# A change to a kernel

A Trainium2 kernel in raw Bass for eight cores. Each change is traced through the code before it is run; then its result is given, and at the end why.

## The inputs

From the reference program:

~~~python
D_MODEL = 1024
BATCH = 8
SEQ = 8192
DEPTH = 1
DEC_BATCH = 16
DEC_SEQ = 32
PAST_LEN = 2048
CHUNK = 64
SGU_CHUNK = 128
N_SGU_HEADS = 4
SGU_WIDTH = D_MODEL // 2
SGU_HEAD_DIM = SGU_WIDTH // N_SGU_HEADS
N_CONV_GROUPS = 4
CONV_WIDTH = D_MODEL // 2
CONV_K = 3
MIX_WIDTH = SGU_WIDTH + CONV_WIDTH
IN_PROJ = 2 * SGU_WIDTH + 3 * CONV_WIDTH
N_MEM = 256
N_MEM_HEADS = 4
MEM_HEAD_DIM = D_MODEL // N_MEM_HEADS
D_FF = -(-8 * D_MODEL // (3 * 256)) * 256
ALPHA = (2.0 * DEPTH) ** 0.25
BETA = (8.0 * DEPTH) ** -0.25
LN_EPS = 1e-5
kernel_name = 'hybrid_sgu_shortconv_memxattn_step'
def setup_inputs(seed: int = 0) -> dict:
    key = jax.random.key(seed)
    ks = iter(jax.random.split(key, 40))
    nrm = lambda shape, scale: jax.random.normal(next(ks), shape, jnp.float32) * scale
    gain = lambda shape: 1.0 + nrm(shape, 0.01)
    L = DEPTH
    return {
        'x_prompt': nrm((BATCH, SEQ, D_MODEL), 1.0),
        'x_sample': nrm((DEC_BATCH, DEC_SEQ, D_MODEL), 1.0),
        'cache_mem_k': nrm((L, DEC_BATCH, N_MEM, N_MEM_HEADS, MEM_HEAD_DIM), 1.0),
        'cache_mem_v': nrm((L, DEC_BATCH, N_MEM, N_MEM_HEADS, MEM_HEAD_DIM), BETA),
        'state_conv': nrm((L, DEC_BATCH, CONV_K - 1, CONV_WIDTH), 1.0),
        'mem_prompt': nrm((BATCH, N_MEM, D_MODEL), 1.0),
        'w_in': nrm((L, D_MODEL, IN_PROJ), D_MODEL ** -0.5),
        'sgu_ln_g': gain((L, N_SGU_HEADS, SGU_HEAD_DIM)),
        'sgu_ln_b': nrm((L, N_SGU_HEADS, SGU_HEAD_DIM), 0.01),
        'w_s': nrm((L, N_SGU_HEADS, SGU_CHUNK, SGU_CHUNK), SGU_CHUNK ** -0.5),
        'b_s': gain((L, N_SGU_HEADS, SGU_CHUNK)),
        'w_conv': nrm((L, CONV_K, CONV_WIDTH), CONV_K ** -0.5),
        'w_out': nrm((L, MIX_WIDTH, D_MODEL), BETA * MIX_WIDTH ** -0.5),
        'ln_mix_g': gain((L, D_MODEL)),
        'ln_mix_b': nrm((L, D_MODEL), 0.01),
        'w_q': nrm((L, D_MODEL, D_MODEL), D_MODEL ** -0.5),
        'w_mem_k': nrm((L, D_MODEL, D_MODEL), D_MODEL ** -0.5),
        'w_mem_v': nrm((L, D_MODEL, D_MODEL), BETA * D_MODEL ** -0.5),
        'w_mem_o': nrm((L, D_MODEL, D_MODEL), BETA * D_MODEL ** -0.5),
        'ln_mem_g': gain((L, D_MODEL)),
        'ln_mem_b': nrm((L, D_MODEL), 0.01),
        'w_gate': nrm((L, D_MODEL, D_FF), D_MODEL ** -0.5),
        'w_up': nrm((L, D_MODEL, D_FF), D_MODEL ** -0.5),
        'w_down': nrm((L, D_FF, D_MODEL), BETA * D_FF ** -0.5),
        'ln_ffn_g': gain((L, D_MODEL)),
        'ln_ffn_b': nrm((L, D_MODEL), 0.01),
    }
~~~

## The kernel

This version passes the check below. Parts that the changes do not touch are left out, as marked.

~~~python
import contextlib
import numpy as np
import concourse.bass as bass
import concourse.mybir as mybir
from concourse.bass_utils import run_bass_kernel_spmd
F32 = mybir.dt.float32
BF16 = mybir.dt.bfloat16
FP16 = mybir.dt.float16
AF = mybir.ActivationFunctionType
ALU = mybir.AluOpType
AX = mybir.AxisListType
D = 1024
# ... lines 13 to 15 left out
NCORES = 8
# ... lines 17 to 47 left out
        self.dma = stream is not None
# ... lines 49 to 51 left out
        self.size = size
# ... lines 53 to 60 left out
class Sched:
# ... lines 62 to 71 left out
    def op(self, eng, fn, cost, key, reads=(), writes=(), dwrites=(), dma=None, size=0):
# ... lines 73 to 89 left out
        if dma is not None and dma in self.stream_last:
# ... lines 91 to 234 left out
    def emit(self, final_wait_eng="sync"):
# ... lines 236 to 266 left out
        with contextlib.ExitStack() as st:
            sems = {e: st.enter_context(nc.semaphore("s_" + e)) for e in COMPUTE}
            dsems = {s: st.enter_context(nc.semaphore("d_" + s)) for s in self.stream_cnt}
# ... lines 270 to 297 left out
def c_dve(n, psum=False):
    return ((146 if psum else 64) + n) / 960.0 + (0.0 if psum else 0.08)
def c_act(n, ptrs=0):
    return 0.162 + n * 0.000844 + 0.093 * ptrs
def c_pool(n):
    return 0.25 + 0.0021 * n
def c_pe(n, k=1):
    return k * max(0.058, 0.00042 * n)
def build(NT):
# ... lines 307 to 310 left out
    def din(name, shape, dt=F32):
        return nc.dram_tensor(name, shape, dt, kind="ExternalInput").ap()
    def dout(name, shape, dt=F32):
        return nc.dram_tensor(name, shape, dt, kind="ExternalOutput").ap()
# ... lines 315 to 330 left out
    w_mo = din("w_mem_o", [D, D])
# ... lines 332 to 338 left out
    mk_o = dout("mem_k_prompt", [256, D])
    mv_o = dout("mem_v_prompt", [256, D])
# ... lines 341 to 349 left out
    midx = {n: i for i, n in enumerate(mnames)}
    wscM = nc.dram_tensor("wscM", [len(mnames), 128, 2048], BF16, kind="Internal").ap()
# ... lines 352 to 354 left out
    with contextlib.ExitStack() as st:
        def T(name, shape, dt):
            return st.enter_context(nc.sbuf_tensor(name, shape, dt))
        RM = 5
        RF = 4
        mring = [T("mring%d" % i, [128, 2048], BF16) for i in range(RM)]
        fring = [T("fring%d" % i, [128, 2048], FP16) for i in range(RF)]
        stg = T("stg", [128, 3840], F32)
        xres = [T("xres%d" % i, [128, 4, D], F32) for i in range(2)]
        xT = T("xT", [128, 8, 512], BF16)
        mixT = T("mixT", [128, 8, 512], BF16)
# ... lines 366 to 368 left out
        x2T = T("x2T", [128, 8, 512], FP16)
# ... lines 370 to 372 left out
        vb = T("vb", [128, 4, 512], BF16)
        xin = T("xin", [128, 512], F32)
        acc = T("acc", [128, 512], F32)
        tb = T("tb", [128, 512], F32)
# ... lines 377 to 388 left out
        identb = T("identb", [128, 128], BF16)
        identh = T("identh", [128, 128], FP16)
# ... lines 391 to 408 left out
        S = Sched(nc, 8)
        B = {}
        def buf(name):
            if name not in B:
                B[name] = Buf(name)
            return B[name]
        def bufs(*names):
            return [buf(n) for n in names]
        def alias(new, old):
            ops = []
            for o in old:
                ops.extend(o.writers)
                ops.extend(o.readers)
                ops.extend(o.prev)
            for n in new:
                n.readers.extend(ops)
        KEY = [0.0]
        SPAN = [0.0, 1.0, 0.0, 1.0]
        def span(base, length, total):
            SPAN[0], SPAN[1], SPAN[2], SPAN[3] = base, length, 0.0, total
            KEY[0] = base
        def op(eng, fn, cost, reads=(), writes=(), dwrites=(), dma=None, size=0, dk=0.0):
            if eng == "tensor":
                SPAN[2] += cost
                KEY[0] = SPAN[0] + SPAN[1] * min(1.0, SPAN[2] / SPAN[3])
            return S.op(eng, fn, cost, KEY[0] + dk, reads, writes, dwrites, dma, size)
        def ld(fn, reads, writes, stream, size, dk=-0.04, dwrites=()):
            return op("sync", fn, 0.07, reads, writes, dwrites, stream, size, dk)
        nleases = {"F": 0, "M": 0}
        def lease(kind):
            nleases[kind] += 1
            return Lease(kind, nleases[kind] - 1)
        def bk(L):
            return banks[L.bank]
# ... lines 443 to 459 left out
        def gl(fn, writes, stream, size=1000):
# ... lines 461 to 478 left out
        L = lease("M")
# ... lines 480 to 483 left out
        L = lease("M")
# ... lines 485 to 490 left out
        L = lease("M")
# ... lines 492 to 500 left out
        L = lease("M")
        def f(e, L=L):
            for h in range(4):
                e.matmul(bk(L)[:, h * 128:(h + 1) * 128], lhsT=cx[0][:, h * 128:(h + 1) * 128], rhs=tb[:, h * 128:(h + 1) * 128],
                         start=(h == 0), stop=False, skip_group_check=True)
            return e.matmul(bk(L)[:, :], lhsT=sg[1][0:1, 0:128], rhs=sg[0][0:1, :], start=False, stop=True, skip_group_check=True)
        op("tensor", f, 2.0, reads=bufs("cx0", "tb", "sg0", "sg1"), writes=[L])
        op("vector", lambda e, L=L: e.tensor_copy(out=Bsb[:].rearrange("p h i -> p (h i)"), in_=bk(L)[:]), 0.7, reads=[L], writes=bufs("Bsb"))
        L = lease("M")
        def f(e, L=L):
            for h in range(4):
                e.matmul(bk(L)[:, h * 64:(h + 1) * 64], lhsT=cx[0][0:64, h * 128:(h + 1) * 128], rhs=acc[0:64, h * 64:(h + 1) * 64],
                         start=(h == 0), stop=False, skip_group_check=True)
            return e.matmul(bk(L)[:, 0:256], lhsT=sg[1][0:1, 0:128], rhs=sg[1][0:1, 128:384], start=False, stop=True, skip_group_check=True)
        op("tensor", f, 2.0, reads=bufs("cx0", "acc", "sg1", "sg1x"), writes=[L])
        op("vector", lambda e, L=L: e.tensor_copy(out=Bss[:].rearrange("p h i -> p (h i)"), in_=bk(L)[:, 0:256]), 0.5, reads=[L], writes=bufs("Bss"))
        alias(bufs("cxh0"), bufs("cx0"))
        alias(bufs("cxh1"), bufs("cx1"))
        sctr = [0]
        cctr = [0]
        stg_slots = [(stg[:, 0:1024], bufs("in0")), (stg[:, 1024:2048], bufs("in1"))]
        for i in range(3):
            stg_slots.append((snaps[i][:], bufs("sn%d" % (2 * i), "sn%d" % (2 * i + 1))))
        def stage(src, a):
            i = sctr[0] % 5
            sctr[0] += 1
            ap, bl = stg_slots[i]
            view = ap[:, 0:a * src.shape[2]].rearrange("p (a n) -> p a n", a=a)
            ld(lambda e: e.dma_start(out=view, in_=src), (), bl, "sl%d" % i, a * src.shape[2] * 512)
            return view, bl
        def cast(dst, src, reads, dwrites, n=1024, scale=None):
            cctr[0] += 1
            if cctr[0] % 2 or scale is not None:
                sc = 1.0 if scale is None else scale
                op("scalar", lambda e: e.activation(out=dst, in_=src, func=AF.Copy, scale=sc), c_act(n), reads=reads, dwrites=dwrites)
            else:
                op("vector", lambda e: e.tensor_copy(out=dst, in_=src), c_dve(n), reads=reads, dwrites=dwrites)
        def krows(w, r0, nk, c0, n):
            return w[r0:r0 + nk * 128, c0:c0 + n].rearrange("(k p) n -> p k n", p=128)
        msrc = {}
        for k in range(2):
            msrc["v%d" % k] = [krows(w_in, k * 512 + j * 256, 2, 512, 512) for j in range(2)]
            for n in range(2):
                for nm, w in (("o", w_out), ("mk", w_mk), ("mv", w_mv), ("q", w_q)):
                    msrc["%s%d%d" % (nm, n, k)] = [krows(w, k * 512 + j * 256, 2, n * 512, 512) for j in range(2)]
        for m in range(4):
# ... lines 547 to 558 stand in the diff
                for j in range(2):
# ... lines 560 to 573 stand in the diff
            nb = src.shape[1] // 128
            def f(e):
                v = bk(L)[:].bitcast(dt)
                for c in range(nb):
                    r = e.transpose(v[:, c * SP:(c + 1) * SP], src[:, c * 128:(c + 1) * 128], idt[0:SP, 0:SP])
                return r
            op("tensor", f, nb * 0.056, reads=(sbuf_ if isinstance(sbuf_, list) else [sbuf_]) + [ib], writes=[L])
# ... lines 581 to 583 left out
        def nx16():
            i = xctr[0] % NX16
            xctr[0] += 1
            return x16[i], buf("x16_%d" % i)
        hflat = hT[:].rearrange("p k t -> p (k t)").bitcast(BF16)
        xflat = Xb[:].rearrange("p k t -> p (k t)").bitcast(BF16)
        x2flat = x2T[:].rearrange("p k t -> p (k t)").bitcast(BF16)
        memT = Tb[:].rearrange("p a k t -> p (a k t)").bitcast(BF16)[:, 0:2048].rearrange("p (k t) -> p k t", k=8)
        KT = x2flat[:, 0:2048].rearrange("p (k t) -> p k t", k=8)
        VT = x2flat[:, 2048:4096].rearrange("p (k t) -> p k t", k=8)
        WqT = hflat[:, 0:8192].rearrange("p (k t) -> p k t", k=8)
        pc = [hflat[:, 8192:10240], xflat[:, 0:2048]]
# ... lines 596 to 609 stand in the diff
                            v = bk(L)[:].bitcast(BF16)
                            for d2 in range(2):
                                for r in range(4):
                                    d = dp * 2 + d2
                                    x = e.transpose(v[:, (d2 * 4 + r) * 128:(d2 * 4 + r + 1) * 128],
                                                    t[:, r * 512 + d * 128:r * 512 + (d + 1) * 128], identb[:])
                            return x
                        op("tensor", f, 0.5, reads=[b, buf("identb")], writes=[L])
                        op("scalar", lambda e, L=L, dh=dh, dp=dp, rh=rh: e.activation(
# ... lines 619 to 636 stand in the diff
                for r in range(4):
                    L = lease("M")
                    def f(e, L=L, r=r):
                        if w == 0:
                            for hh in range(2):
                                for dc in range(2):
                                    x = e.matmul(bk(L)[:, hh * 256:(hh + 1) * 256],
                                                 lhsT=WqT[:, (n * 2 + hh) * 2 + dc, (kh * 4 + r) * 128:(kh * 4 + r + 1) * 128],
                                                 rhs=KT[:, (n * 2 + hh) * 2 + dc, :], start=(hh == 0 and dc == 0), stop=(dc == 1),
                                                 skip_group_check=True)
                        else:
                            h = kh * 2 + r // 2
                            mc = r % 2
# ... lines 650 to 653 left out
                    op("tensor", f, 0.43, reads=bufs(*(("WqT", "KT0", "KT1") if w == 0 else ("wmo", "VT0", "VT1"))), writes=[L])
                    cctr[0] += 1
                    dstp = pc[pi][:, r * 512:(r + 1) * 512]
                    if cctr[0] % 2:
                        op("scalar", lambda e, L=L, dstp=dstp: e.activation(out=dstp, in_=bk(L)[:], func=AF.Copy), c_act(512),
                           reads=[L], dwrites=bufs("pc%d" % pi))
                    else:
# ... lines 661 to 690 stand in the diff
                        ap, b = fold(w, n, kh)
                        nme = "%s%d%d" % ("ag"[w], n, kh)
                        ld(lambda e, ap=ap, nme=nme: e.dma_start(out=wscM[midx[nme]], in_=ap), [b], bufs("W" + nme),
                           "pc%d" % ((pctr[0] - 1) % 2), 524288)
# ... lines 695 to 722 stand in the diff
            alias([buf(n) for n in hbufs()], bufs("WqT", "pc0"))
            alias([buf("X_%d" % p) for p in range(6)], bufs("pc1"))
            alias([buf("x2_%d_%d" % (k, s)) for k in range(2) for s in range(4)], bufs("KT0", "KT1", "VT0", "VT1"))
            alias(bufs("T1", "T2", "T4"), bufs("memT0", "memT1"))
            alias([buf("fr%d" % i) for i in range(RF)], bufs("wmo"))
# ... lines 728 to 743 left out
        def fload(src, names):
            ap, nm = fslot()
# ... lines 746 to 748 left out
            dst = ap[:, 0:n]
            if len(src.shape) == 3:
                dst = dst.rearrange("p (a n) -> p a n", a=src.shape[1])
            ld(lambda e: e.dma_start(out=dst, in_=src), bufs(*names), bufs(nm), nm, n * 256)
            return ap, buf(nm)
        def ffirst(units, n, dram, name):
            ap, nm = fslot()
            for src, a, dst, scale in units:
                v, bl = stage(src, a)
# ... lines 758 to 760 left out
        def gpiece(p, F, kh, first):
# ... lines 762 to 768 left out
            for mat, w in ((0, w_gate), (1, w_up)):
                src = krows(w, kh * 512, 4, F * 1408 + p * 256, n)
# ... lines 771 to 773 left out
        def dpiece(kh, nh, cg, first):
# ... lines 775 to 781 left out
            for c in range(0, nk, 2):
                a = min(2, nk - c)
                src = krows(w_down, (kh * 11 + cg * 4 + c) * 128, a, nh * 512, 512)
# ... lines 785 to 787 left out
        def sum_unit(kind, a, b, key):
# ... lines 789 to 806 left out
            def tt(d, x, y, o, rd, wr):
                op("vector", lambda e: e.tensor_tensor(out=v[:, d, :], in0=v[:, x, :], in1=v[:, y, :], op=o), 0.45, reads=rd, writes=wr)
            b0, b1, b2, b3 = [buf("su%d_%d" % (i, q)) for q in range(4)]
# ... lines 810 to 824 left out
        def ctx(pos):
            c = Ctx()
            c.smp, c.SP, c.ns, c.last = False, 128, 4, pos == NPOS - 1
            c.xr, c.xrn = xres[pos % 2], "xr%d" % (pos % 2)
            c.xT, c.xTn, c.mixT, c.mxn, c.vb, c.vbn, c.x2T, c.x2n = xT, "xT", mixT, "mx", vb, "vb", x2T, "x2"
# ... lines 830 to 837 stand in the diff
        CS.xT, CS.xTn = m3[:, 0:512].rearrange("p (k t) -> p k t", k=8), "xTS"
        CS.mixT, CS.mxn = m3[:, 512:1024].rearrange("p (k t) -> p k t", k=8), "mxS"
        PTs = [CS.mixT, m3[:, 1024:1536].rearrange("p (k t) -> p k t", k=8)]
        CS.vb, CS.vbn = m3[:, 1536:2048].rearrange("p (s d) -> p s d", s=1), "vbS"
        m4 = mring[4][:].bitcast(FP16)
        CS.x2T, CS.x2n = m4[:, 0:512].rearrange("p (k t) -> p k t", k=8), "x2S"
        hS = m4[:, 512:1920].rearrange("p (k t) -> p k t", k=22)
        DS = Bss[:].rearrange("p h i -> p (h i)").bitcast(FP16)[:, 0:256].rearrange("p (k t) -> p k t", k=4)
        CS.rows = xs
        CS.col = 4
        def xrb(c, s):
            return bufs("%s_%d_0" % (c.xrn, s), "%s_%d_1" % (c.xrn, s))
        def ln_stats(li, c, s, n):
# ... lines 851 to 857 stand in the diff
            m = mvl[li]
            bm, br, bn = bufs("mvl%d_%d" % (li, i), "rsl%d_%d" % (li, i), "nml%d_%d" % (li, i))
            op("vector", lambda e: e.bn_aggr(out=m[0:SP, i, 0:2], in_=stl[li][0:SP, i, :]), 0.2, reads=bufs("stl%d_%d" % (li, i)), writes=[bm])
            op("vector", lambda e: e.tensor_scalar(out=m[0:SP, i, 2:3], in0=m[0:SP, i, 1:2], scalar1=EPS, scalar2=None, op0=ALU.add), 0.16,
               reads=[bm], writes=[br])
            op("gpsimd", lambda e: e.tensor_tensor(out=m[0:SP, i, 3:4], in0=m[0:SP, i, 2:3], in1=mhalf[0:SP, 0:1], op=ALU.pow), 1.2,
               reads=[br, buf("mhalf")], writes=[br])
            if li < 2:
                op("vector", lambda e: e.scalar_tensor_tensor(out=xv, in0=xv, scalar=m[0:SP, i, 0:1], in1=lng[li][0:SP, :],
                                                              op0=ALU.subtract, op1=ALU.mult), 1.4,
                   reads=bx + [bm] + bufs("lng%d" % li), writes=bx)
# ... lines 869 to 881 stand in the diff
            op("scalar", lambda e: e.activation(out=xv, in_=xv, func=AF.Identity, scale=m[0:SP, i, 3:4], bias=m[0:SP, i, 4:5]),
               c_act(1024, 2), reads=bx + [br, bn], writes=bx)
            op("gpsimd", lambda e: e.tensor_tensor(out=xv, in0=xv, in1=lng[li][0:SP, :], op=ALU.mult), c_pool(1024),
               reads=bx + bufs("lng%d" % li), writes=bx)
            op("gpsimd", lambda e: e.tensor_tensor(out=xv, in0=xv, in1=lnb[li][0:SP, :], op=ALU.add), c_pool(1024),
               reads=bx + bufs("lnb%d" % li), writes=bx)
        def resid_ln(L, c, s, n, li):
            x = c.xr[0:c.SP, s, n * 512:(n + 1) * 512]
            bx = bufs("%s_%d_%d" % (c.xrn, s, n))
# ... lines 891 to 893 left out
        def proj(names, c, s, n, li):
            L = lease("M")
            SP = c.SP
            for j, (t, b) in enumerate(names):
                def f(e, t=t, j=j):
                    for k in range(4):
                        r = e.matmul(bk(L)[0:SP, :], lhsT=c.mixT[:, j * 4 + k, s * SP:(s + 1) * SP], rhs=t[:, k * 512:(k + 1) * 512],
                                     start=(j == 0 and k == 0), stop=(j == 1 and k == 3))
                    return r
# ... lines 903 to 905 left out
        def softmax(L, SP, mask, dst, db):
# ... lines 907 to 922 left out
            tr8(P[0:SP, :], bp, SP, identb, buf("identb"), dst, db, "M", BF16)
        def front(c):
            smp, SP, ns = c.smp, c.SP, c.ns
            subs = range(ns)
            Tn = SP * ns
            for s in subs:
# ... lines 929 to 939 stand in the diff
                   xrb(c, s), "%s_%d" % (c.xrn, s), 524288, dk=0.2)
            def xb(s):
                return bufs("%s_%d" % (c.xTn, s))
            xall = [buf("%s_%d" % (c.xTn, s)) for s in subs]
            pv = yield ["v0", "v1"]
            for s in subs:
                L = lease("M")
                for j in range(2):
                    def f(e, L=L, s=s, j=j):
                        for k in range(4):
                            r = e.matmul(bk(L)[0:SP, :], lhsT=c.xT[:, j * 4 + k, s * SP:(s + 1) * SP], rhs=pv[j][0][:, k * 512:(k + 1) * 512],
                                         start=(j == 0 and k == 0), stop=(j == 1 and k == 3))
                        return r
# ... lines 953 to 966 left out
                def f(e, L=L, s=s, R4=R4, out=None):
                    for h in range(4):
                        hs = slice(h * 128, (h + 1) * 128)
                        r = e.activation(out=c.vb[0:SP, s, hs] if out is None else out[0:SP, hs], in_=bk(L)[0:SP, hs], func=AF.Identity,
                                         scale=R4[0:SP, 1, h:h + 1], bias=R4[0:SP, 2, h:h + 1])
                    return r
# ... lines 973 to 989 left out
                    def f(e, L=L, j=j):
                        for k in range(j * 4, j * 4 + 4):
                            r = e.matmul(bk(L)[:, 0:Tn], lhsT=tm[:, k * 256 + off:k * 256 + off + 128], rhs=c.xT[:, k, 0:Tn],
                                         start=(k == 0), stop=(k == 7))
                        return r
# ... lines 995 to 1022 left out
                def f(e, L=L, m=m):
                    for s in subs:
                        r = e.matmul(bk(L)[:, s * SP:(s + 1) * SP], lhsT=c.vb[0:SP, s, m * 128:(m + 1) * 128], rhs=WT[0:SP, m, :],
                                     start=(s == 0), stop=True, skip_group_check=True)
                    return r
# ... lines 1028 to 1038 left out
            if smp or c.last:
                nr = 4 if smp else 2
                src = halo_s if smp else halo_p
                L = lease("M")
                op("tensor", lambda e, L=L: [e.transpose(bk(L)[0:nr, m * 128:(m + 1) * 128], src[:, m, 0:nr], identf[:]) for m in range(4)][-1],
                   0.5, reads=[buf(("halos%d" if smp else "halo%d") % m) for m in range(4)] + bufs("identf"), writes=[L])
                op("scalar", lambda e, L=L: e.activation(out=xin[0:nr, :], in_=bk(L)[0:nr, :], func=AF.Copy), c_act(512), reads=[L], writes=bufs("xin"))
                ld(lambda e: e.dma_start(out=cvs_o if smp else cvp_o, in_=xin[0:nr, :]), bufs("xin"), (), "ocv", 4096)
            for n in range(2):
                po = yield ["o%d0" % n, "o%d1" % n]
# ... lines 1049 to 1055 stand in the diff
                got = [mload(n) for n in want[0]]
                assert all(w == want[0] for w in want)
                want = [next_or_none(g, got) for g in gens]
        def next_or_none(g, got):
            try:
                return g.send(got)
# ... lines 1062 to 1067 stand in the diff
                    L = lease("M")
                    for j in range(2):
                        def f(e, L=L, s=s, j=j, pa=pa):
                            for k in range(4):
                                r = e.matmul(bk(L)[:, :], lhsT=c.xT[:, j * 4 + k, s * 128:(s + 1) * 128], rhs=pa[j][0][:, k * 512:(k + 1) * 512],
                                             start=(j == 0 and k == 0), stop=(j == 1 and k == 3))
                            return r
# ... lines 1075 to 1080 stand in the diff
                    proj(pg, c, s, n, 1)
                    if n == 1:
                        ln_tail(1, c, s)
        def finish(c, s, dst):
            ln_tail(2, c, s)
            ld(lambda e: e.dma_start(out=dst, in_=c.xr[0:c.SP, s, :]), xrb(c, s), (), "y%s_%d" % (c.xrn, s), 524288, dk=0.5)
# ... lines 1087 to 1100 left out
        def ffn(c):
# ... lines 1102 to 1139 left out
                        def f(e, L=L, ft=ft, base=base, ks=ks, ms=ms, mat=mat, R=R, fresh=fresh, nf=nf):
                            for fi in range(nf):
                                for k in range(4):
                                    o = base + k * ks + mat * ms + fi * 128
                                    r = e.matmul(bk(L)[:, fi * 256:(fi + 1) * 256], lhsT=ft[:, o:o + 128], rhs=R[:, k, :],
                                                 start=(fresh and fi == 0 and k == 0), stop=(k == 3), skip_group_check=True)
                            return r
# ... lines 1147 to 1185 left out
            def resid(L, s, n, first):
                x = c.xr[:, s, n * 512:(n + 1) * 512]
                bx = bufs("%s_%d_%d" % (c.xrn, s, n))
# ... lines 1189 to 1194 left out
            dst = yp[c.pos * 512:(c.pos + 1) * 512, :]
# ... lines 1196 to 1207 left out
                        def f(e, L=Ls[j], ft=ft, opnd=opnd, nc_=nc_, cg=cg, fresh=fresh):
                            for c in range(nc_):
                                r = e.matmul(bk(L)[:], lhsT=opnd[c][0], rhs=ft[:, c * 512:(c + 1) * 512],
                                             start=(fresh and cg == 0 and c == 0), stop=(cg == 2 and c == nc_ - 1), skip_group_check=True)
                            return r
# ... lines 1213 to 1251 left out
        def gated(Lg, Lu, w, dst, hb, shape=None):
# ... lines 1253 to 1263 left out
        def ffn_plain(c, cs, first):
            x2b = [[buf("x2_%d_%d" % (k, s)) for s in range(4)] for k in range(2)]
            for p in range(6):
# ... lines 1267 to 1270 left out
                for F in range(2):
                    L = {}
                    for kh in range(2):
# ... lines 1274 to 1278 left out
                                def f(e, L=L[(mat, fi)], ft=ft, kh=kh, o=mat * n + fi * 128, n=n):
                                    for k in range(4):
                                        r = e.matmul(bk(L)[:], lhsT=ft[:, k * 2 * n + o:k * 2 * n + o + 128], rhs=x2T[:, kh * 4 + k, :],
                                                     start=(kh == 0 and k == 0), stop=(kh == 1 and k == 3))
                                    return r
                                op("tensor", f, c_pe(512, 4), reads=[bf] + x2b[kh], writes=[L[(mat, fi)]])
                        if cs is not None:
                            def f(e, ft=ft, F=F, kh=kh, n=n, nf=nf, Ls=Ls):
                                for mat in range(2):
                                    for fi in range(nf):
                                        c0 = ((mat * 2 + F) * nf + fi) * 64
                                        for k in range(4):
                                            o = k * 2 * n + mat * n + fi * 128
                                            r = e.matmul(bk(Ls)[:, c0:c0 + 64], lhsT=ft[:, o:o + 128], rhs=cs.x2T[:, kh * 4 + k, :],
                                                         start=(F == 0 and kh == 0 and mat == 0 and fi == 0 and k == 0), stop=(k == 3),
                                                         skip_group_check=True)
# ... lines 1295 to 1301 left out
            dst = yp[c.pos * 512:(c.pos + 1) * 512, :]
# ... lines 1303 to 1311 left out
                            def f(e, L=Lt[s], ft=ft, kh=kh, cg=cg, nk=nk, s=s):
                                for k in range(nk):
                                    r = e.matmul(bk(L)[:], lhsT=hT[:, kh * 11 + cg * 4 + k, s * 128:(s + 1) * 128], rhs=ft[:, k * 512:(k + 1) * 512],
                                                 start=(kh == 0 and cg == 0 and k == 0), stop=(kh == 1 and cg == 2 and k == nk - 1))
                                return r
# ... lines 1317 to 1319 left out
                            def f(e, L=Ls, ft=ft, kh=kh, cg=cg, nk=nk):
                                for k in range(nk):
                                    r = e.matmul(bk(L)[0:64, :], lhsT=hS[:, kh * 11 + cg * 4 + k, :], rhs=ft[:, k * 512:(k + 1) * 512],
                                                 start=(kh == 0 and cg == 0 and k == 0), stop=(kh == 1 and cg == 2 and k == nk - 1))
                                return r
# ... lines 1325 to 1328 left out
                    resid_ln(Ls, cs, 0, nh, 2)
            for s in range(4):
                finish(c, s, dst[s * 128:(s + 1) * 128, :])
            if cs is not None:
                finish(cs, 0, ys)
# ... lines 1334 to 1345 stand in the diff
        xts = [buf("X_%d" % p) for p in range(6)] + bufs("T1", "T2", "T4")
        alias(bufs("frX", "frT"), xts + bufs("pc1", "memT0", "memT1"))
        for pos in range(NPOS):
            if pos < NPLAIN:
                span(pos, 1.0, 114.0 + (45.0 if pos == 0 else 0.0))
                ffn_plain(C[pos], CS if pos == 0 else None, pos == 0)
            else:
                span(pos, 1.0, FW)
# ... lines 1354 to 1360 stand in the diff
            if pos == NPLAIN - 1:
                alias([buf(nm) for ap, nm in stg_f], [buf("su%d" % i) for i in range(3)] + [buf("su%d_%d" % (i, q)) for i in range(3) for q in range(4)])
                alias(xts, bufs("frX", "frT"))
                alias([buf("sn%d" % i) for i in range(6)], [])
# ... lines 1365 to 1372 stand in the diff
                alias(bufs("mr4"), bufs("x2S_0_0", "x2S_1_0") + [buf("hS_%d" % p) for p in range(6)])
                MS[0] = [0, 1, 2, 3, 4]
                mctr[0] = 0
        S.plan()
        S.emit()
# ... lines 1378 to 1414 left out
def run(inputs, NT):
# ... lines 1416 to 1418 left out
    R = res.results
    y_prompt = np.stack([R[c]["y_prompt"] for c in range(NCORES)]).reshape(NCORES, NT * 512, D)
    y_sample = np.concatenate([R[c]["y_sample"].reshape(2, 32, D) for c in range(NCORES)], axis=0)
    mk = np.stack([R[c]["mem_k_prompt"].reshape(256, 4, 256) for c in range(NCORES)])[None]
    mv = np.stack([R[c]["mem_v_prompt"].reshape(256, 4, 256) for c in range(NCORES)])[None]
# ... lines 1424 to 1427 left out
    return tuple(np.ascontiguousarray(o.astype(np.float32)) for o in outs)
def kernel(**inputs):
    return run(inputs, 16)
~~~

## The check

Each version is built for the chip and then run in the instruction-level simulator with its race detector on. The run must end, and the outputs must be finite and agree with the reference within bounds. A version can fail by a data race, a semaphore race, a deadlock, NaN or inf, wrong values, a read of memory that it has not written, or a refusal by the build. The simulator fills memory that was never written with NaN and refuses most reads of bytes that still belong to an earlier tile.

## Change 1, to the kernel above

~~~diff
--- before.py
+++ after.py
@@ -547,12 +547,13 @@
             msrc["x%d" % m] = [krows(w_in, 0, 8, 2048 + m * 128, 128), krows(w_in, 0, 8, 1536 + m * 128, 128)]
             msrc["b%d" % m] = [krows(w_in, 0, 8, 1024 + m * 128, 128), krows(w_in, 0, 8, m * 128, 128)]
         mctr = [0]
-        MS = [[0, 1, 3]]
+        MS = [[0, 1, 3, 5]]
+        MAP = [r[:] for r in mring] + [stg[:, 2048:3072].bitcast(BF16)]
         have = set()
         def mload(name):
             i = MS[0][mctr[0] % len(MS[0])]
             mctr[0] += 1
-            t = mring[i]
+            t = MAP[i]
             b = buf("mr%d" % i)
             if name in msrc and name not in have:
                 have.add(name)
@@ -560,14 +561,14 @@
                     wide = name[0] in "xb"
                     v, bl = stage(msrc[name][j], 8 if wide else 2)
                     if wide:
-                        dst = t[:].rearrange("p (k n) -> p k n", n=256)[:, :, j * 128:(j + 1) * 128]
+                        dst = t.rearrange("p (k n) -> p k n", n=256)[:, :, j * 128:(j + 1) * 128]
                     else:
                         dst = t[:, j * 1024:(j + 1) * 1024].rearrange("p (a n) -> p a n", a=2)
                     cast(dst, v, bl, [b])
                 if name in midx:
-                    ld(lambda e: e.dma_start(out=wscM[midx[name]], in_=t[:]), [b], bufs("W" + name), "mw%d" % i, 524288, dk=0.3)
+                    ld(lambda e: e.dma_start(out=wscM[midx[name]], in_=t), [b], bufs("W" + name), "mw%d" % i, 524288, dk=0.3)
             else:
-                ld(lambda e: e.dma_start(out=t[:], in_=wscM[midx[name]]), bufs("W" + name), [b], "mr%d" % i, 524288)
+                ld(lambda e: e.dma_start(out=t, in_=wscM[midx[name]]), bufs("W" + name), [b], "mr%d" % i, 524288)
             return t, b
         def tr8(src, sbuf_, SP, idt, ib, dst, dbufs, kind, dt):
             L = lease(kind)
@@ -596,14 +597,51 @@
         def wmo(c):
             return fring[c // 2][:].bitcast(BF16)[:, (c % 2) * 1024:(c % 2 + 1) * 1024]
         def memory():
+            qS = CS.vb[:, 0, :].rearrange("p (k t) -> p k t", k=8)
             for mc in range(2):
                 v, bl = stage(memp[mc * 128:(mc + 1) * 128, :].rearrange("(a p) n -> p a n", a=1), 1)
                 xx, bx = nx16()
                 cast(xx.rearrange("p (a n) -> p a n", a=1), v, bl, [bx])
                 tr8(xx, bx, 128, identb, buf("identb"), memT[:, :, mc * 128:(mc + 1) * 128], bufs("memT%d" % mc), "M", BF16)
+            for c in range(8):
+                v, bl = stage(w_mo[c * 128:(c + 1) * 128, :].rearrange("(a p) n -> p a n", a=1), 1)
+                cast(wmo(c).rearrange("p (a n) -> p a n", a=1), v, bl, bufs("wmo"))
+            for wi, (nm, dst, b_d, out) in enumerate((("mk", KT, "KT", mk_o), ("mv", VT, "VT", mv_o))):
+                xx = [nx16() for mc in range(2)]
+                for n in range(2):
+                    t0, b0 = mload("%s%d0" % (nm, n))
+                    t1, b1 = mload("%s%d1" % (nm, n))
+                    for mc in range(2):
+                        L = lease("M")
+                        for tt, bb, k0 in ((t0, b0, 0), (t1, b1, 4)):
+                            def f(e, L=L, tt=tt, k0=k0, mc=mc):
+                                for k in range(4):
+                                    r = e.matmul(bk(L)[:], lhsT=memT[:, k0 + k, mc * 128:(mc + 1) * 128],
+                                                 rhs=tt[:, k * 512:(k + 1) * 512], start=(k0 + k == 0), stop=(k0 + k == 7))
+                                return r
+                            op("tensor", f, c_pe(512, 4), reads=[bb, buf("memT%d" % mc)], writes=[L])
+                        ot, bo = ((acc, "acc"), (tb, "tb"))[mc]
+                        op("scalar", lambda e, L=L, ot=ot: e.activation(out=ot[:], in_=bk(L)[:], func=AF.Copy), c_act(512),
+                           reads=[L], writes=bufs(bo))
+                        ld(lambda e, ot=ot, mc=mc, n=n, out=out: e.dma_start(
+                            out=out[mc * 128:(mc + 1) * 128, n * 512:(n + 1) * 512], in_=ot[:]), bufs(bo), (), "okv%d" % mc, 262144)
+                        op("vector", lambda e, L=L, x=xx[mc][0], n=n: e.tensor_copy(out=x[:, n * 512:(n + 1) * 512], in_=bk(L)[:]),
+                           c_dve(512, True), reads=[L], dwrites=[xx[mc][1]])
+                for mc in range(2):
+                    tr8(xx[mc][0], xx[mc][1], 128, identb, buf("identb"), dst[:, :, mc * 128:(mc + 1) * 128],
+                        bufs("%s%d" % (b_d, mc)), "M", BF16)
+            Lq = lease("M")
             for rh in range(2):
                 for dh in range(2):
                     t, b = mload("q%d%d" % (dh, rh))
+                    def f(e, t=t, rh=rh, dh=dh):
+                        for d in range(4):
+                            for r in range(4):
+                                x = e.matmul(bk(Lq)[:, (dh * 4 + d) * 64:(dh * 4 + d + 1) * 64], lhsT=t[:, r * 512 + d * 128:r * 512 + (d + 1) * 128],
+                                             rhs=CS.xT[:, rh * 4 + r, 0:64], start=(rh == 0 and dh == 0 and d == 0 and r == 0),
+                                             stop=(rh == 1 and r == 3), skip_group_check=True)
+                        return x
+                    op("tensor", f, 16 * 0.06, reads=[b] + bufs("xTS_0"), writes=[Lq])
                     for dp in range(2):
                         L = lease("M")
                         def f(e, L=L, t=t, dp=dp):
@@ -619,18 +657,20 @@
                             out=WqT[:, dh * 4 + dp * 2:dh * 4 + dp * 2 + 2, rh * 512:(rh + 1) * 512],
                             in_=bk(L)[:].bitcast(BF16).rearrange("p (d r) -> p d r", d=2), func=AF.Copy, scale=1.0 / 16.0),
                            c_act(1024), reads=[L], dwrites=bufs("WqT"))
-            for c in range(8):
-                v, bl = stage(w_mo[c * 128:(c + 1) * 128, :].rearrange("(a p) n -> p a n", a=1), 1)
-                cast(wmo(c).rearrange("p (a n) -> p a n", a=1), v, bl, bufs("wmo"))
+            op("scalar", lambda e: e.activation(out=qS, in_=bk(Lq)[:].rearrange("p (k t) -> p k t", k=8), func=AF.Copy, scale=1.0 / 16.0),
+               c_act(512), reads=[Lq], writes=bufs("vbS_0"))
             pctr = [0]
             def load_kv(q, wi):
                 src = (ck, cv)[wi][q - 1]
-                dst, b_d = ((KT, "KT"), (VT, "VT"))[wi]
+                got = []
                 for mc in range(2):
                     v, bl = stage(src[mc * 128:(mc + 1) * 128, :].rearrange("(a p) n -> p a n", a=1), 1)
                     x1_, bx = nx16()
                     cast(x1_.rearrange("p (a n) -> p a n", a=1), v, bl, [bx])
-                    tr8(x1_, bx, 128, identb, buf("identb"), dst[:, :, mc * 128:(mc + 1) * 128], bufs("%s%d" % (b_d, mc)), "M", BF16)
+                    got.append((x1_, bx))
+                    if wi == 0:
+                        tr8(x1_, bx, 128, identb, buf("identb"), KT[:, :, mc * 128:(mc + 1) * 128], bufs("KT%d" % mc), "M", BF16)
+                return got
             def fold(w, n, kh):
                 pi = pctr[0] % 2
                 pctr[0] += 1
@@ -661,30 +701,6 @@
                         op("vector", lambda e, L=L, dstp=dstp: e.tensor_copy(out=dstp, in_=bk(L)[:]), c_dve(512, True),
                            reads=[L], dwrites=bufs("pc%d" % pi))
                 return pc[pi], buf("pc%d" % pi)
-            for wi, (nm, dst, b_d, out) in enumerate((("mk", KT, "KT", mk_o), ("mv", VT, "VT", mv_o))):
-                xx = [nx16() for mc in range(2)]
-                for n in range(2):
-                    t0, b0 = mload("%s%d0" % (nm, n))
-                    t1, b1 = mload("%s%d1" % (nm, n))
-                    for mc in range(2):
-                        L = lease("M")
-                        for tt, bb, k0 in ((t0, b0, 0), (t1, b1, 4)):
-                            def f(e, L=L, tt=tt, k0=k0, mc=mc):
-                                for k in range(4):
-                                    r = e.matmul(bk(L)[:], lhsT=memT[:, k0 + k, mc * 128:(mc + 1) * 128],
-                                                 rhs=tt[:, k * 512:(k + 1) * 512], start=(k0 + k == 0), stop=(k0 + k == 7))
-                                return r
-                            op("tensor", f, c_pe(512, 4), reads=[bb, buf("memT%d" % mc)], writes=[L])
-                        ot, bo = ((acc, "acc"), (tb, "tb"))[mc]
-                        op("scalar", lambda e, L=L, ot=ot: e.activation(out=ot[:], in_=bk(L)[:], func=AF.Copy), c_act(512),
-                           reads=[L], writes=bufs(bo))
-                        ld(lambda e, ot=ot, mc=mc, n=n, out=out: e.dma_start(
-                            out=out[mc * 128:(mc + 1) * 128, n * 512:(n + 1) * 512], in_=ot[:]), bufs(bo), (), "okv%d" % mc, 262144)
-                        op("vector", lambda e, L=L, x=xx[mc][0], n=n: e.tensor_copy(out=x[:, n * 512:(n + 1) * 512], in_=bk(L)[:]),
-                           c_dve(512, True), reads=[L], dwrites=[xx[mc][1]])
-                for mc in range(2):
-                    tr8(xx[mc][0], xx[mc][1], 128, identb, buf("identb"), dst[:, :, mc * 128:(mc + 1) * 128],
-                        bufs("%s%d" % (b_d, mc)), "M", BF16)
             for w in range(2):
                 for n in range(2):
                     for kh in range(2):
@@ -695,28 +711,35 @@
             for q in (1, 2):
                 load_kv(q, 0)
                 for n in range(2):
-                    pa = [fold(0, n, kh) for kh in range(2)]
                     L = lease("M")
-                    for j in range(2):
-                        def f(e, L=L, j=j, pa=pa):
-                            for k in range(4):
-                                r = e.matmul(bk(L)[0:64, :], lhsT=CS.xT[:, j * 4 + k, 0:64], rhs=pa[j][0][:, k * 512:(k + 1) * 512],
-                                             start=(j == 0 and k == 0), stop=(j == 1 and k == 3))
-                            return r
-                        op("tensor", f, c_pe(512, 4), reads=[pa[j][1], buf("xTS_0")], writes=[L])
+                    def f(e, L=L, n=n):
+                        for hh in range(2):
+                            for dc in range(2):
+                                k = (n * 2 + hh) * 2 + dc
+                                r = e.matmul(bk(L)[0:64, hh * 256:(hh + 1) * 256], lhsT=qS[:, k, :], rhs=KT[:, k, :],
+                                             start=(hh == 0 and dc == 0), stop=(dc == 1), skip_group_check=True)
+                        return r
+                    op("tensor", f, 0.43, reads=bufs("vbS_0", "KT0", "KT1"), writes=[L])
                     softmax(L, 64, q - 1, PTs[q - 1][:, n * 4:(n + 1) * 4, :], [buf("mxS_%d_%d" % (n * 4 + k, q - 1)) for k in range(4)])
+            Lo = lease("M")
+            for q in (1, 2):
+                got = load_kv(q, 1)
+                for mc in range(2):
+                    def f(e, x=got[mc][0], mc=mc, q=q):
+                        for d in range(8):
+                            r = e.matmul(bk(Lo)[:, d * 64:(d + 1) * 64], lhsT=x[:, d * 128:(d + 1) * 128], rhs=PTs[q - 1][:, (d // 2) * 2 + mc, :],
+                                         start=(q == 1 and mc == 0 and d == 0), stop=(q == 2 and mc == 1), skip_group_check=True)
+                        return r
+                    op("tensor", f, 8 * 0.06, reads=[got[mc][1]] + [buf("mxS_%d_%d" % (h * 2 + mc, q - 1)) for h in range(4)], writes=[Lo])
+            op("scalar", lambda e: e.activation(out=CS.xT, in_=bk(Lo)[:].rearrange("p (k t) -> p k t", k=8), func=AF.Copy),
+               c_act(512), reads=[Lo], writes=bufs("xTS_0"))
             Ln = [lease("M") for n in range(2)]
-            for q in (1, 2):
-                load_kv(q, 1)
-                for n in range(2):
-                    for j in range(2):
-                        ap, b = fold(1, n, j)
-                        def f(e, L=Ln[n], j=j, ap=ap, q=q):
-                            for k in range(4):
-                                r = e.matmul(bk(L)[0:64, :], lhsT=PTs[q - 1][:, j * 4 + k, :], rhs=ap[:, k * 512:(k + 1) * 512],
-                                             start=(q == 1 and j == 0 and k == 0), stop=(q == 2 and j == 1 and k == 3))
-                            return r
-                        op("tensor", f, c_pe(512, 4), reads=[b] + [buf("mxS_%d_%d" % (j * 4 + k, q - 1)) for k in range(4)], writes=[Ln[n]])
+            for n in range(2):
+                def f(e, L=Ln[n], n=n):
+                    for d in range(8):
+                        r = e.matmul(bk(L)[0:64, :], lhsT=CS.xT[:, d, 0:64], rhs=wmo(d)[:, n * 512:(n + 1) * 512], start=(d == 0), stop=(d == 7))
+                    return r
+                op("tensor", f, c_pe(512, 8), reads=bufs("xTS_0", "wmo"), writes=[Ln[n]])
             for n in range(2):
                 resid_ln(Ln[n], CS, 0, n, 1)
             ln_tail(1, CS, 0)
@@ -830,8 +853,10 @@
             c.rows = xp[pos * 512:(pos + 1) * 512, :]
             c.col = 0
             c.pos = pos
+            c.late = False
             return c
         CS = Ctx()
+        CS.late = False
         CS.smp, CS.SP, CS.ns, CS.last = True, 64, 1, False
         CS.xr, CS.xrn = mring[2][:].bitcast(F32).rearrange("p (s d) -> p s d", s=1), "xrS"
         m3 = lng[2][:].bitcast(BF16)
@@ -851,7 +876,18 @@
             i = c.col + s
             op("vector", lambda e: e.bn_stats(out=stl[li][0:c.SP, i, n * 6:(n + 1) * 6], in_=c.xr[0:c.SP, s, n * 512:(n + 1) * 512]),
                c_dve(512), reads=bufs("%s_%d_%d" % (c.xrn, s, n)), dwrites=bufs("stl%d_%d" % (li, i)))
-        def ln_tail(li, c, s):
+        def ln_out(li, c, s):
+            SP = c.SP
+            xv = c.xr[0:SP, s, :]
+            bx = xrb(c, s)
+            xx, bxx = nx16()
+            dt, idt, ib = ((BF16, identb, "identb"), (FP16, identh, "identh"))[li]
+            x6 = xx[0:SP, :].bitcast(dt)
+            op("scalar", lambda e: e.activation(out=x6, in_=xv, func=AF.Copy), c_act(1024), reads=bx, writes=[bxx])
+            dst = (c.xT, c.x2T)[li][:, :, s * SP:(s + 1) * SP]
+            db = bufs("%s_%d" % (c.xTn, s)) if li == 0 else bufs("%s_0_%d" % (c.x2n, s), "%s_1_%d" % (c.x2n, s))
+            tr8(x6, bxx, SP, idt, buf(ib), dst, db, "M", dt)
+        def ln_tail(li, c, s, defer=False):
             SP, i = c.SP, c.col + s
             xv = c.xr[0:SP, s, :]
             bx = xrb(c, s)
@@ -869,13 +905,8 @@
                 op("vector", lambda e: e.scalar_tensor_tensor(out=xv, in0=xv, scalar=m[0:SP, i, 3:4], in1=lnb[li][0:SP, :],
                                                               op0=ALU.mult, op1=ALU.add), 1.38,
                    reads=bx + [br] + bufs("lnb%d" % li), writes=bx)
-                xx, bxx = nx16()
-                dt, idt, ib = ((BF16, identb, "identb"), (FP16, identh, "identh"))[li]
-                x6 = xx[0:SP, :].bitcast(dt)
-                op("scalar", lambda e: e.activation(out=x6, in_=xv, func=AF.Copy), c_act(1024), reads=bx, writes=[bxx])
-                dst = (c.xT, c.x2T)[li][:, :, s * SP:(s + 1) * SP]
-                db = bufs("%s_%d" % (c.xTn, s)) if li == 0 else bufs("%s_0_%d" % (c.x2n, s), "%s_1_%d" % (c.x2n, s))
-                tr8(x6, bxx, SP, idt, buf(ib), dst, db, "M", dt)
+                if not defer:
+                    ln_out(li, c, s)
                 return
             op("vector", lambda e: e.tensor_scalar(out=m[0:SP, i, 4:5], in0=m[0:SP, i, 0:1], scalar1=-1.0, scalar2=m[0:SP, i, 3:4],
                                                    op0=ALU.mult, op1=ALU.mult), 0.2, reads=[bm, br], writes=[bn])
@@ -929,11 +960,14 @@
                 if smp:
                     xx, bx = nx16()
                     bx = [bx]
+                elif c.pos < 2:
+                    i = c.pos * 4 + s
+                    xx, bx = fring[i // 2][:].bitcast(BF16)[:, (i % 2) * 1024:(i % 2 + 1) * 1024], bufs("frx%d" % i)
                 else:
                     xx = (Pbt[:], xin[:].bitcast(BF16), tb[:].bitcast(BF16), acc[:].bitcast(BF16))[s]
                     bx = bufs(*(("P0", "P1"), ("xin",), ("tb",), ("acc",))[s])
                 op("gpsimd", lambda e, s=s, xx=xx: e.dma_start(out=xx[0:SP, :], in_=c.rows[s * SP:(s + 1) * SP, :]), 0.55,
-                   writes=bx, dma="xc%d" % (4 if smp else s), size=524288 if not smp else 262144, dk=-0.4)
+                   writes=bx, dma="xc%d" % (8 if smp else c.pos * 4 + s if c.pos < 2 else s), size=524288 if not smp else 262144, dk=-0.4)
                 tr8(xx[0:SP, :], bx, SP, identb, buf("identb"), c.xT[:, :, s * SP:(s + 1) * SP], bufs("%s_%d" % (c.xTn, s)), "M", BF16)
             for s in subs:
                 ld(lambda e, s=s: e.dma_start(out=c.xr[0:SP, s, :], in_=c.rows[s * SP:(s + 1) * SP, :]), (),
@@ -1049,7 +1083,7 @@
                 for s in subs:
                     proj(po, c, s, n, 0)
             for s in subs:
-                ln_tail(0, c, s)
+                ln_tail(0, c, s, c.late)
         def co_run(gens):
             want = [next(g) for g in gens]
             while want[0] is not None:
@@ -1062,6 +1096,9 @@
             except StopIteration:
                 return None
         def attention(c):
+            scores(c)
+            output(c)
+        def scores(c):
             for n in range(2):
                 pa = [mload("a%d%d" % (n, k)) for k in range(2)]
                 for s in range(4):
@@ -1075,6 +1112,7 @@
                         op("tensor", f, c_pe(512, 4), reads=[pa[j][1]] + bufs("%s_%d" % (c.xTn, s)), writes=[L])
                     softmax(L, 128, None, c.mixT[:, n * 4:(n + 1) * 4, s * 128:(s + 1) * 128],
                             [buf("%s_%d_%d" % (c.mxn, n * 4 + k, s)) for k in range(4)])
+        def output(c):
             for n in range(2):
                 pg = [mload("g%d%d" % (n, k)) for k in range(2)]
                 for s in range(4):
@@ -1334,12 +1372,26 @@
         LEAD = 0.2
         MW, FW = 78.0, 100.0
         NPLAIN = min(3, NPOS)
-        span(-2.6, 2.3, 190.0)
+        PW = 225.0
+        M1A = -0.3
+        span(-2.6, 2.3, PW)
         C = [ctx(p) for p in range(NPOS)]
-        co_run([front(C[0]), front(CS)])
+        C1 = C[1]
+        C1.late = True
+        C1.xT, C1.xTn = hflat[:, 0:4096].rearrange("p (k t) -> p k t", k=8), "xT1"
+        C1.vb, C1.vbn = hflat[:, 4096:6144].rearrange("p (s d) -> p s d", s=4), "vb1"
+        C1.mixT, C1.mxn = x2flat[:, 0:4096].rearrange("p (k t) -> p k t", k=8), "mx1"
+        co_run([front(C[0]), front(CS), front(C1)])
+        alias(bufs("WqT", "pc0"), bufs(*["%s_%d" % (n, s) for n in ("xT1", "vb1") for s in range(4)]))
+        alias(bufs("KT0", "KT1", "VT0", "VT1"), [buf("mx1_%d_%d" % (k, s)) for k in range(8) for s in range(4)])
+        alias(bufs("wmo"), bufs(*["frx%d" % i for i in range(8)]))
+        C1.xT, C1.xTn, C1.mixT, C1.mxn = xT, "xT", mixT, "mx"
         memory()
         S.fhold = nleases["M"]
-        attention(C[0])
+        scores(C[0])
+        for s in range(4):
+            ln_out(0, C1, s)
+        output(C[0])
         S.mfree = nleases["M"]
         alias(bufs("lng2"), bufs("xTS_0", "vbS_0") + [buf("mxS_%d_%d" % (k, q)) for k in range(8) for q in range(2)])
         ln_consts(2)
@@ -1354,7 +1406,9 @@
                 ffn(C[pos])
             if pos == 0:
                 S.fbig = nleases["F"]
-                alias(bufs("su0", "su1", "su2"), bufs("in0", "in1"))
+                alias(bufs("su0", "su1", "su2"), bufs("in0", "in1", "mr5"))
+                MS[0] = [0, 1, 3]
+                mctr[0] = 0
                 units = [("g", p, k) for p in range(6) for k in range(4)] + [("d", 0, k) for k in range(11)]
                 for n, u in enumerate(units):
                     sum_unit(u[0], u[1], u[2], 1.0 + 1.8 * n / len(units))
@@ -1365,8 +1419,11 @@
                 FS[0] = fbase + stg_f
                 fctr[0] = 0
             if pos + 1 < NPOS:
-                span(pos - LEAD, 1.0, MW)
-                co_run([front(C[pos + 1])])
+                if pos > 0:
+                    span(pos - LEAD, 1.0, MW)
+                    co_run([front(C[pos + 1])])
+                else:
+                    span(M1A, 0.8, 32.0)
                 attention(C[pos + 1])
             if pos == 0:
                 alias(bufs("mr2"), xrb(CS, 0))
~~~

### Trace

1. The hunks in order:
- `MS` gains slot 5. `MAP` places it on `stg[:, 2048:3072]` as bf16, buffer `mr5`, streams `mr5` and `mw5`.
- `memory()` moves the `wmo` casts and the mk/mv block to the front, adds `qS` (`vbS_0`) and lease `Lq`, and makes `load_kv` return its tiles.
- The sample path uses KT scores, lease `Lo`, `CS.xT`, then two `Ln` leases.
- `late` flags are added. `ln_tail` is split, with the cast and transpose now in `ln_out`.
- The bf16 row loads of positions 0 and 1 go to `fring` halves `frx0..7`, streams `xc0..7`.
- `attention` is split into `scores` and `output`.
- The driver runs `front(C1)` beside C[0] and CS, with C1's `xT`, `vb` and `mixT` in `hflat`/`x2flat`. It then resets `C1.xT` and `C1.mixT` to the shared tensors. `mr5` joins the `su` alias, and the span for position 1 shrinks.

2. Slot 5. `stg` is 3840 fp32 wide. Columns 2048:3072 are 1024 fp32, which is 2048 bf16, the width of an `mring` tile. The staging slots use 0:1024, 1024:2048 and the snaps, so they do not overlap it. Are the later `su` tiles ordered behind it? `alias(bufs("su0", "su1", "su2"), bufs("in0", "in1", "mr5"))` runs after the first FFN is recorded, and `MS[0] = [0, 1, 3]` comes before any later `mload`. Slot 2 is `CS.xr` and slot 4 is `CS.x2T`; both stay out of the list. Setup users of the upper part of `stg`, if any, are in omitted lines.

3. Row loads. For pos 0, s=0, `i = 0` gives `fring[0]` columns 0:1024. For pos 1, s=3, `i = 7` gives `fring[3]` columns 1024:2048. The eight halves are distinct, with stream names xc0..xc7, and the sample takes xc8. `wmo(c)` uses the same halves, and `alias(bufs("wmo"), bufs(*["frx%d"...]))` precedes `memory()`. Closed.

4. The sample query. `qS` is `m3[:, 1536:2048]`, 512 columns as 8 by 64. `Lq` covers 8*64 = 512 fp32, one bank. Its first matmul (rh=0, dh=0, d=0, r=0) has start, clearing the bank's bits. Later first touches overwrite, and the rh=1 group adds. That is the accumulation rule of the Trainium skill's PSUM page. Intervening transposes use other leases, so they do not clear this bank. The final activation reads `Lq` and writes `vbS_0`.

5. `Lo` likewise. q=1, mc=0, d=0 starts; the other seven d regions find clear bits; 4 passes sum. `PTs[q-1][:, (d//2)*2+mc, :]` for d=7, mc=1 is index 7, legal. The reads list h*2+mc for h 0..3, which covers it. The output goes to `CS.xT` after `Lq`'s matmuls read it, guarded by `xTS_0`. Then `wmo(d)[:, n*512:...]` forms row block d of w_mem_o. Consistent.

6. C1's regions. `xT1` is `hflat[:, 0:4096]` and `vb1` is 4096:6144. `hflat` has 22*512 = 11264 elements. `WqT` (0:8192) and `pc0` (8192:10240) get aliases after them. `mx1` takes all 4096 elements of `x2flat`, and KT and VT are aliased after it. The named dependencies look sound.

7. When is a recorded function run? Question: does `front(C1)` still see `hflat` when its instructions are emitted? Functions are passed to `op` and use `bk(L)`, which is `banks[L.bank]`. `lease` returns `Lease(kind, nleases[kind] - 1)` with no bank argument, and `S.fhold` and `S.mfree` are set for a planner called only at `S.plan()`. The functions receive the engine `e`, and `S.emit()` follows the plan. The functions therefore run after the whole driver has executed. Anything they take from `c` by attribute is read then.

8. Which uses are late? In `front`: `lhsT=c.xT[:, j * 4 + k, s * SP:(s + 1) * SP]` inside `def f(e, L=L, s=s, j=j)`, and `rhs=c.xT[:, k, 0:Tn]` inside `def f(e, L=L, j=j)`. `xT` is not bound as a default. In `proj`: `lhsT=c.mixT[:, j * 4 + k, ...]` inside `def f(e, t=t, j=j)`. By contrast, `tr8(..., c.xT[:, :, s * SP:(s + 1) * SP], ...)` passes an already built slice, so C1's transposes do write `hflat`.

9. Run it. After `co_run`, the driver executes `C1.xT, C1.xTn, C1.mixT, C1.mxn = xT, "xT", mixT, "mx"`. At emission C1's v matmul for s=0, k=0 takes `xT[:, 0, 0:128]`, position 0's rows, while its recorded dependency is `xT1_0`. The middle trips (x and b pieces) do the same. C1's `proj` reads `mixT`, with dependencies recorded under the old name `mx1`. Buffer names passed to `bufs` were evaluated at record time, so access and dependency now name different memory. `C1.vb` is not reassigned and stays right.

10. Does this meet a race before the final comparison? Each yielded weight piece serves C[0], CS, then C1. The lines that write the mix are omitted. The neighbouring style, `out=c.vb[0:SP, s, hs]` inside `f`, suggests a late `c.mixT`, in which case C1's writes also land in shared `mixT`. C[0]'s `proj` waits only for the `mx` buffers written by C[0]. C1's last mix write carries `mx1` and follows C1's own matmuls, so nothing makes C[0]'s PE read wait for it, nor it for that read. That is an unordered read and write on different engines.

11. If the mix writes were bound early, C1 would write `x2flat` and project from `mixT` holding C[0]'s mix. The `xT` reads by C1 are likewise unprotected from C[0]'s `ln_out` evacuation, recorded against `xT_s` readers only. PE instruction order may cover some of these by accident: matmuls complete in program order on TensorE, and the evacuation waits for a later transpose. Even so, position 1 would be computed from position 0's input, which leaves finite wrong values.

12. Remaining places. `scores(C[0])` finishes recording its `xT` reads before `ln_out(0, C1, s)` writes `xT`, under the restored name, so that order is tracked. `output(C[0])` reads only `mixT`. C1's later attention uses `xT` and `mixT` correctly named. `late` is false on CS and the other positions. Closed.

13. Weighing. The wrong operand for C1 is certain on every schedule, from the printed late `c.xT` and `c.mixT`. Its effect breaks the tie between memory and tracked dependency, and the race detector acts before the outputs are compared. The forecast is a data race on shared `mixT` (or `xT`) between C[0] and C1; wrong values are the second possibility, if the omitted mix writes are bound early and the PE order hides the rest.

Verdict before the run: it fails with a data race (chance of passing: 4 in 100).

### Result

The version failed with a data race.

~~~text
RaceCondition: Single-core race (core 0)
WRITE(mixT) without proper synchronization with prior op READ(mixT) which is PE instruction #598, but this WRITE is only synchronized with PE instructions through #582.
Prior Instruction I-740 :  PE Matmult out=[dt.float32@bank2_set:[[512, 128], [1, 512]]] in=[dt.bfloat16@stg_set+5632:[[7680, 128], [1, 512]], dt.bfloat16@mixT_set+3584:[[4096, 128], [1, 128]]] start_tensor_calc=False stop_tensor_calc=True tile_size=(128, 128) tile_position=(0, 0)  update:S[s_tensor]++1
Current Instruction I-24904 : DVE TensorTensor out=[dt.bfloat16@mixT_set+3584:[[4096, 128], [1, 512]]] in=[dt.float32@bank4_set:[[512, 128], [1, 512]], dt.float32@acc_set:[[512, 128], [1, 512]]] op=AluOpType.mult  update:S[s_vector]++1
~~~

## Trying a fix

Steps 9 and 10 hold: late `c.mixT` sends C1's write (I-24904, 512 columns at `mixT_set+3584`, k=7) into shared `mixT`. It is ordered through PE #582 only; the 128-column read #598 (I-740) is likely C[0]'s `proj`. C1 must stay private, with a fresh context afterwards.

~~~diff
--- before.py
+++ after.py
@@ -1386,5 +1386,5 @@
         alias(bufs("KT0", "KT1", "VT0", "VT1"), [buf("mx1_%d_%d" % (k, s)) for k in range(8) for s in range(4)])
         alias(bufs("wmo"), bufs(*["frx%d" % i for i in range(8)]))
-        C1.xT, C1.xTn, C1.mixT, C1.mxn = xT, "xT", mixT, "mx"
+        C1 = C[1] = ctx(1)
         memory()
         S.fhold = nleases["M"]
~~~

The recorded closures keep the old context, whose `xT`, `vb` and `mixT` stay in `hflat` and `x2flat` under the names already recorded. `ln_out`, `attention` and `ffn_plain` get a new context on the shared tensors, with the same `xres` slot. Names, costs and leases stay equal, so the plan should too. The risks are an attribute set in a left-out line of `front`, or a hidden fault in the slot 5 or memory code. Chance of passing: 85 in 100.

The patched version passed the check.

The run confirms that separate contexts cure the fault in the simulator; the patched version was not run on a chip. Order is not added and nothing of the change is given up: `front(C1)` still runs beside C[0] and CS. The run does not show which position's `proj` made read #598. That C[0] made it stays likely, since the message names the tensor but no context. The lines that write the mix are left out, so that C1 made the reported write is also inferred, from the message and from the patch that passed. The hunks on slot 5 and `memory()` passed only together with the rest.

## Why change 1 failed

The deciding rule comes from the code: buffer names are bound at recording, attributes read inside a closure at emission. In the kernel before the change each context kept one set of tensors, so its closures and its recorded names matched. `front(C[0])` ran beside `front(CS)`, whose tensors are separate, and each of the other fronts was recorded in a `co_run` of its own.

A chip is harmed too: the Trainium skill's architecture page calls unsynchronised access by two engines a real hazard, and on any schedule C1's front multiplies from the shared `xT`, not from the `hflat` region that holds its own transposed rows.

The trace in hindsight. The forecast of a data race was right, by the real cause. Steps 7 to 10 decided it, and they hold. Step 7 rested on the left-out planner and on the left-out part of `emit`, and step 10 guessed from `out=c.vb[0:SP, s, hs]` that the mix writes are late-bound. The reported DVE write to `mixT` fits that guess and settles the doubt in step 11 about early binding, if the pair is the likely one. Step 11's `xT` hazard was not reported; the patched version removes it with the same edit. Step 2's doubt about setup users of `stg` stays with left-out lines, though the patched version met no fault there.

To carry over. When a change gives an object temporary tensors and later resets its attributes, check whether recorded closures read those attributes at emission: names taken at recording and memory taken later can then disagree.
